# A change to a kernel

A Trainium2 kernel in raw Bass. Each change is traced through the code before it is run; then its result is given, and at the end why.

## The inputs

From the reference program:

~~~python
D_MODEL = 2048
BATCH = 1
SEQ = 256
DEPTH = 1
N_META = 16
RWKV_HEAD = 64
RWKV_HEADS = D_MODEL // RWKV_HEAD
RWKV_DIM = RWKV_HEADS * RWKV_HEAD
DECAY_LORA = 96
ICL_LORA = 96
GATE_LORA = 256
DECAY_SCALE = math.exp(-0.5)
GN_EPS = 64e-5
POOL_WINDOWS = (2, 4, 8, 16)
POOL_GROUPS = len(POOL_WINDOWS)
POOL_DIM = D_MODEL // 2
POOL_GROUP_DIM = POOL_DIM // POOL_GROUPS
N_BRANCHES = 2
RWKV_SPLITS = (RWKV_DIM, RWKV_DIM, RWKV_DIM, DECAY_LORA, ICL_LORA, GATE_LORA)
RWKV_COLS = sum(RWKV_SPLITS)
IN_COLS = RWKV_COLS + POOL_DIM + N_BRANCHES * D_MODEL
PEER_HEADS = 8
PEER_TOPK = 16
N_KEYS = 128
N_EXPERTS = N_KEYS * N_KEYS
PEER_KEY_DIM = 256
PEER_HALF = PEER_KEY_DIM // 2
PEER_BLOCK = 128
DN_ALPHA = (2.0 * DEPTH) ** 0.25
DN_BETA = (8.0 * DEPTH) ** -0.25
LN_EPS = 1e-5
kernel_name = 'hybrid_rwkv7_pool_peer_deepnorm'
_drawn_inputs = setup_inputs
def setup_inputs(seed: int = 0) -> dict:
    key = jax.random.key(seed)
    ks = iter(jax.random.split(key, 40))
    nrm = lambda shape, scale: jax.random.normal(next(ks), shape, jnp.float32) * scale
    uni = lambda shape, lo, hi: jax.random.uniform(next(ks), shape, jnp.float32, lo, hi)
    L, D = DEPTH, D_MODEL
    return {
        'x': nrm((BATCH, SEQ, D), 1.0),
        'meta_tokens': nrm((N_META, D), 1.0),
        'ln_in_g': 1.0 + nrm((D,), 0.05),
        'ln_in_b': nrm((D,), 0.05),
        'w_in': nrm((L, D, IN_COLS), D ** -0.5),
        'mu_shift': uni((L, RWKV_COLS), 0.0, 1.0),
        'w0': uni((L, RWKV_DIM), -4.0, 2.0),
        'w_w2': nrm((L, DECAY_LORA, RWKV_DIM), DECAY_LORA ** -0.5),
        'a0': nrm((L, RWKV_DIM), 0.5),
        'w_a2': nrm((L, ICL_LORA, RWKV_DIM), ICL_LORA ** -0.5),
        'w_g2': nrm((L, GATE_LORA, RWKV_DIM), GATE_LORA ** -0.5),
        'k_k': 0.85 + nrm((L, RWKV_DIM), 0.05),
        'k_a': 1.0 + nrm((L, RWKV_DIM), 0.05),
        'r_k': nrm((L, RWKV_HEADS, RWKV_HEAD), 0.1),
        'gn_g': 1.0 + nrm((L, RWKV_DIM), 0.05),
        'gn_b': nrm((L, RWKV_DIM), 0.05),
        'w_pool': nrm((L, POOL_GROUPS, POOL_GROUP_DIM, POOL_GROUP_DIM), POOL_GROUP_DIM ** -0.5),
        'pool_scale': 1.0 + nrm((L, POOL_DIM), 0.1),
        'b_gate': nrm((L, N_BRANCHES, D), 0.1),
        'w_branch_a': nrm((L, RWKV_DIM, D), RWKV_DIM ** -0.5),
        'w_branch_b': nrm((L, POOL_DIM, D), POOL_DIM ** -0.5),
        'w_out': nrm((L, D, D), DN_BETA * D ** -0.5),
        'ln1_g': 1.0 + nrm((L, D), 0.05),
        'ln1_b': nrm((L, D), 0.05),
        'w_q_peer': nrm((L, D, PEER_HEADS * PEER_KEY_DIM), D ** -0.5),
        'sub_keys': nrm((L, 2, N_KEYS, PEER_HALF), PEER_HALF ** -0.5),
        'u_table': nrm((L, N_EXPERTS, D), D ** -0.5),
        'v_table': nrm((L, N_EXPERTS, D), DN_BETA),
        'ln2_g': 1.0 + nrm((L, D), 0.05),
        'ln2_b': nrm((L, D), 0.05),
    }
def setup_inputs(seed=0):
    import zlib
    import numpy as np
    out = dict(_drawn_inputs(seed))
    spreads = {}
    factors = {}
    for name, (base, spread) in spreads.items():
        noise = np.random.default_rng([zlib.crc32(name.encode()), seed]).standard_normal(out[name].shape)
        drawn = base * np.exp(spread * noise) if base else spread * noise
        out[name] = __import__('jax').numpy.asarray(drawn.astype(out[name].dtype))
    for name, factor in factors.items():
        out[name] = (out[name] * factor).astype(out[name].dtype)
    return out
~~~

## The kernel

This version passes the check below. Parts that the changes do not touch are left out, as marked.

~~~python
import concourse.bass as bass
from concourse import mybir
from contextlib import ExitStack
import numpy as np
F32 = mybir.dt.float32
I32 = mybir.dt.int32
U32 = mybir.dt.uint32
F32R = mybir.dt.float32r
ALU = mybir.AluOpType
ACT = mybir.ActivationFunctionType
AX = mybir.AxisListType
P = 128
D = 2048
KT = D // P
META = 16
SEQ = 256
T = META + SEQ
TT = SEQ // P
HEAD = 64
PAIRS = D // P
CH = 64
NCH = 5
TP = NCH * CH
# ... lines 24 to 29 left out
LORA0 = 3 * D
POOL0 = LORA0 + DECAY_LORA + ICL_LORA + GATE_LORA
POOL_DIM = D // 2
# ... lines 33 to 35 left out
TOPK = 16
# ... lines 37 to 78 left out
def wait(eng, sem, value):
    if not isinstance(value, int) or value > 0:
        eng.wait_ge(sem, value)
def leading_bits(nc, high, x):
    return nc.vector.tensor_copy(high.bitcast(F32R), x)
def rest_bits(eng, low, x, high):
    return eng.tensor_tensor(low.bitcast(F32R), x, high, ALU.subtract)
def split(nc, high, low, x):
    leading_bits(nc, high, x)
    nc.vector.drain()
    return rest_bits(nc.vector, low, x, high)
def product(nc, out, wts, x, start, stop):
    (wh, wl), (xh, xl) = wts, x
    for n, (a, b) in enumerate(((wh, xh), (wh, xl), (wl, xh))):
        mm = nc.tensor.matmul(out, a.bitcast(F32R), b.bitcast(F32R), start=start and n == 0, stop=stop and n == 2)
    return mm
def input_stage(k, w):
    nc = k.nc
    with ExitStack() as ctx:
        xm = k.sb("x_meta", [META, D], ctx=ctx)
        gam = k.sb("ln_in_gamma", [P, D], ctx=ctx)
        bet = k.sb("ln_in_beta", [P, D], ctx=ctx)
        raw = k.sb("raw_vectors", [P, 2, P], ctx=ctx)
# ... lines 102 to 114 left out
        def _(sp):
# ... lines 116 to 118 left out
            sp.dma_start(gam[:], w["ln_in_g"].rearrange("(a d) -> a d", a=1).to_broadcast((P, D))).then_inc(s_gb, 16)
            sp.dma_start(bet[:], w["ln_in_b"].rearrange("(a d) -> a d", a=1).to_broadcast((P, D))).then_inc(s_gb, 16)
            sp.dma_start(k.const[:], w["consts"]).then_inc(s_const, 16)
            src = w["w_in"][0].rearrange("(k p) c -> p k c", p=P)
# ... lines 123 to 125 left out
        def _(pool):
            mu = w["mu_shift"][0, 0:3 * D].rearrange("(r c) -> r c", c=P)
            nc.gpsimd.memset(raw[:], 0.0).then_inc(s_zero, 1)
# ... lines 129 to 131 left out
            rows += [w["r_k"][0].rearrange("(r two) c -> r (two c)", two=2)]
# ... lines 133 to 135 left out
            for r in rows:
                done = 0
                while done < r.shape[0]:
                    n = min(r.shape[0] - done, P - at % P)
                    pool.dma_start(raw[at % P:at % P + n, at // P, :], r[done:done + n, :]).then_inc(s_raw, 16)
# ... lines 141 to 146 left out
        def _(dve):
            def rest_of_tile(i):
                _, n, t0 = (tiles[1:] + tiles[:1])[i]
                for q in range(4):
                    g = 4 * i + q + 1
                    dve.wait_ge(s_out, g)
                    rest_bits(nc.vector, k.hT[:, 4 * q:4 * q + 4, t0:t0 + n], tp[q][:, 0:4 * n].rearrange("p (k t) -> p k t", k=4),
# ... lines 154 to 187 left out
        def _(act):
# ... lines 189 to 192 left out
            for i, (_, n, t0) in enumerate(tiles[1:] + tiles[:1]):
                for q in range(4):
                    g += 1
                    act.wait_ge(s_turn, g)
                    nc.scalar.copy(k.hT_high[:, 4 * q:4 * q + 4, t0:t0 + n].bitcast(F32R),
                                   tp[(g - 1) % 4][:, 0:4 * n].rearrange("p (k t) -> p k t", k=4)).then_inc(s_out, 1)
        @block.tensor
        def _(pe):
            pe.wait_ge(s_const, 16)
            pe.wait_ge(s_raw, 16 * n_dma)
            nc.tensor.transpose(pv[:, 0:P], raw[:, 0, :], ident)
            nc.tensor.transpose(pv[:, P:2 * P], raw[:, 1, :], ident).then_inc(s_pv, 1)
            g = 0
            for i, (x, n, _) in enumerate(tiles[1:] + tiles[:1]):
                pe.wait_ge(s_h, i + 1)
                for q in range(4):
                    g += 1
                    if g > 4:
                        pe.wait_ge(s_rest, g - 4)
                    for j in range(4):
                        mm = nc.tensor.transpose(tp[(g - 1) % 4][:, j * n:(j + 1) * n],
                                                 x[:, (4 * q + j) * P:(4 * q + j + 1) * P], ident[0:n, 0:n])
                    mm.then_inc(s_turn, 1)
def lora_stage(k, w):
    nc = k.nc
    with ExitStack() as ctx:
        raw = k.lora_raw
        wh, wt = (k.sb(f"lora_weights{n}", [P, KT, POOL0 - LORA0], ctx=ctx) for n in ("_high", "_rest"))
        pp = [k.ps(f"lora_project{i}", [P, T], ctx) for i in range(len(k.lora_tiles))]
        s_w, s_split = k.s_lora_w, k.sem("lora_split")
        s_mm, s_own, s_mix = k.sem("lora_projected"), k.sem("lora_own"), k.sem("lora_mixed")
        block = ctx.enter_context(nc.Block())
        @block.tensor
        def _(pe):
            for g in range(4):
                pe.wait_ge(s_split, g + 1)
                for i, (c0, n) in enumerate(k.lora_tiles):
                    for kt in range(4 * g, 4 * g + 4):
                        mm = product(nc, pp[i][0:n, :], [x[:, kt, c0 - LORA0:c0 - LORA0 + n] for x in (wh, wt)],
                                     (k.hT_high[:, kt, :], k.hT[:, kt, :]), kt == 0, kt == KT - 1)
                    if g == 3:
                        mm.then_inc(s_mm, 1)
        @block.vector
        def _(dve):
            for g in range(4):
                dve.wait_ge(s_w[g], 16)
                split(nc, *(x[:, 4 * g:4 * g + 4, :] for x in (wh, wt, raw))).then_inc(s_split, 1)
            for i, (_, n) in enumerate(k.lora_tiles):
                dve.wait_ge(s_own, i + 1)
                nc.vector.scalar_tensor_tensor(out=k.lora[0:n, i, 1:T], in0=pp[i][0:n, 0:T - 1], scalar=k.mu_lora[0:n, i:i + 1],
                                               in1=k.lora[0:n, i, 1:T], op0=ALU.mult, op1=ALU.add).then_inc(s_mix, 1)
        @block.scalar
        def _(act):
            for i, (_, n) in enumerate(k.lora_tiles):
                act.wait_ge(s_mm, i + 1)
                nc.scalar.activation(k.lora[0:n, i, :], pp[i][0:n, :], ACT.Copy, scale=k.om_lora[0:n, i:i + 1]).then_inc(s_own, 1)
            for i, f in ((0, ACT.Tanh), (2, ACT.Sigmoid), (3, ACT.Sigmoid)):
                act.wait_ge(s_mix, i + 1)
# ... lines 251 to 266 stand in the diff
    nc = k.nc
    with ExitStack() as ctx:
        sb = lambda name, shape: k.sb(name, shape, ctx=ctx)
# ... lines 270 to 276 stand in the diff
        r, kx, v = two("r", [P, TP]), two("k", [P, TP]), two("v", [P, TP])
        sg, am, cs, csm = sb("decay_sigmoid", [P, TP]), sb("rate", [P, TP]), sb("decay_sum", [P, TP]), sb("decay_sum_prev", [P, TP])
        pe_, pi, pm = sb("decay_prod", [P, TP]), sb("decay_prod_inv", [P, TP]), sb("decay_prod_prev", [P, TP])
        kn, sq, rn = sb("k_for_norm", [P, TP]), sb("k_square", [P, TP]), sb("k_rnorm", [P, TP])
        k2, t1, rk = sb("k_mixed", [P, TP]), sb("k_scale", [P, TP]), sb("r_k_prod", [P, TP])
        gate, bon = three("gate", [P, SEQ]), three("bonus", [P, SEQ])
        ast, rst = two("A_st", [P, NCH, CH]), two("R_st", [P, NCH, CH])
        bst, kst, vst = (sb(n, [P, NCH, CH]) for n in ("B_st", "K_st", "V_st"))
        ends = two("chunk_decay", [P, NCH])
        lt, xs, zs = (sb(n, [P, NCH, CH]) for n in ("LT_st", "X_st", "Z_st"))
        mt, ys = two("MT_st", [P, NCH, CH]), two("Y_st", [P, NCH, CH])
        rbt, rkt, tok = two("RBT_st", [P, 4, CH]), two("RKT_st", [P, 4, CH]), two("BKV_by_token", [P, 3 * NCH - 2, CH])
        rhs, u, spc, s = sb("rhs", [P, CH]), sb("U", [P, CH]), sb("S_decayed", [P, CH]), two("S", [P, CH])
        yc, ysq, rstd = sb("y", [P, SEQ]), sb("y_square", [P, SEQ]), sb("y_rstd", [P, SEQ])
        pr = [k.ps(f"project{i}", [P, 512], ctx) for i in range(2)]
        low = k.ps("low_rank", [P, 512], ctx)
# ... lines 293 to 299 stand in the diff
                 "done", "zero", "rst")
        q = {n: k.sem(f"r_{n}") for n in names}
        n_zero = 9
        ones = k.const[:, C_ONES:C_ONES + P]
        turn = k.const[:, C_IST:C_IST + CH]
        heads = (slice(0, HEAD), slice(HEAD, P))
        real = slice(PAD, TP)
        rhs_ps, u_ps, mean_ps, var_ps = ch[0][:, 0:CH], ch[0][:, CH:2 * CH], ch[0][:, 256:512], ch[0][:, 0:256]
        s_ps, y_ps = ch[1][:, 0:CH], ch[1][:, P:P + SEQ]
        def mask(c0, n):
            return k.const[:, c0:c0 + CH].rearrange("p (c t) -> p c t", c=1).to_broadcast((P, n, CH))
        def by_head(out, wts, x, start=True, stop=True):
            for h in heads:
                mm = nc.tensor.matmul(out[h], wts[h], x[h], start=start, stop=stop)
            return mm
        def by_token(par, n, c):
            return tok[par][:, n * (NCH - 1) + c, :]
# ... lines 317 to 323 stand in the diff
                        units[name](i, p, p % 2)
        W = w["w_in"][0].rearrange("(k p) c -> p k c", p=P)
        Wg = w["w_g2"][0].rearrange("(j p) c -> p j c", p=P)
        block = ctx.enter_context(nc.Block())
        @block.sync
# ... lines 329 to 336 stand in the diff
                    sp.dma_start(dst, src).then_inc(q["lora_w"], 16)
        @block.gpsimd
        def _(pool):
            for t in (*r, *kx, *v, sg, am):
                nc.gpsimd.memset(t[:, 0:PAD], 0.0).then_inc(q["zero"], 1)
            nc.gpsimd.memset(eps[:], GN_EPS).then_inc(q["zero"], 1)
        @block.tensor
        def _(pe):
            at = [0]
            def f(n, b, par):
                for _ in range(n):
                    i, kt = divmod(at[0], KT)
                    u, kh = divmod(at[0], HK)
                    if kt == 0:
                        wait(pe, q["shifted"], b * 3 + i - 1)
                    if kh == 0:
                        wait(pe, q["split"], b * 6 + u + 1)
                    mm = product(nc, pr[(3 * par + i) % 2][:, 0:T], (wh[u % 3][:, kh, :], wt[u % 3][:, kh, :]),
                                 (k.hT_high[:, kt, :], k.hT[:, kt, :]), kt == 0, kt == KT - 1)
                    if kh == HK - 1:
                        mm.then_inc(q["project"], 1)
                    at[0] = (at[0] + 1) % (3 * KT)
            def lw(_, p, par):
                wait(pe, q["lora_w"], p * 48 + 48)
                wait(pe, q["tok"], p * 2)
                wait(pe, q["bonr"], p)
                nc.tensor.matmul(low[:, 0:T], ww2[:], k.lora[0:DECAY_LORA, 0, :], start=True, stop=True).then_inc(q["lora_mm"], 1)
            def la(_, p, par):
                wait(pe, q["sig"], p * 3 + 1)
                nc.tensor.matmul(low[:, 0:T], wa2[:], k.lora[0:ICL_LORA, 1, :], start=True, stop=True).then_inc(q["lora_mm"], 1)
            def lg(_, p, par):
                wait(pe, q["sig"], p * 3 + 2)
                for j in range(2):
                    mm = nc.tensor.matmul(low[:, 0:SEQ], wg2[:, j, :], k.lora[:, 2 + j, META:T], start=(j == 0), stop=(j == 1))
                mm.then_inc(q["lora_mm"], 1)
            def nm(_, p, par):
                wait(pe, q["sig"], p * 3 + 3)
                wait(pe, q["ksq"], p + 1)
                nc.tensor.matmul(low[:, 0:TP], ones, sq[:], start=True, stop=True).then_inc(q["norm"], 1)
            def bo(_, p, par):
                wait(pe, q["nroot"], p + 1)
                wait(pe, q["rk"], p + 1)
                nc.tensor.matmul(low[:, 0:SEQ], ones, rk[:, CH:TP], start=True, stop=True).then_inc(q["bonus"], 1)
            def gr(_, p, par):
                wait(pe, q["st"], p + 1)
                wait(pe, q["kst"], p + 1)
                wait(pe, q["Y"], p * LEVELS)
                for n, lhs, rh in ((0, bst, ast[par]), (1, ast[par], bst), (2, kst, ast[par])):
                    for c in range(NCH):
                        mm = by_head(inv[n][:, c * CH:(c + 1) * CH], lhs[:, c, :], rh[:, c, :])
                    mm.then_inc(q["gram"], 1)
            def rb(_, p, par):
                wait(pe, q["rst"], p + 1)
# ... lines 390 to 393 left out
            def rk_(_, p, par):
# ... lines 395 to 408 left out
            def Z(i, p, par):
# ... lines 410 to 416 left out
                mm.then_inc(q["Z"], 1)
            def W_(i, p, par):
                wait(pe, q["Zst"], p * 5 + i)
                wait(pe, q["Y"], p * LEVELS + i)
                if i == 1:
                    wait(pe, q["rbr"], p * 2 + 2)
                    wait(pe, q["mtr"], p + 1)
                if i < LEVELS - 1:
                    for c in chunks(i):
                        mm = by_head(inv[2][:, c * CH:(c + 1) * CH], ys[par][:, c, :], zs[:, c, :])
                    mm.then_inc(q["W"], 1)
                for c in chunks(i):
                    mm = by_head(inv[1][:, c * CH:(c + 1) * CH], zs[:, c, :], ys[par][:, c, :])
                mm.then_inc(q["WT"], 1)
            def r_(c, p, par):
                if c == 0:
                    wait(pe, q["Y"], p * LEVELS + LEVELS)
                    wait(pe, q["tok"], p * 2 + 2)
                    wait(pe, q["vsqrt"], p)
                mm = by_head(rhs_ps, mt[par][:, c, :], by_token(par, 2, c), stop=(c == 0))
                if c:
                    wait(pe, q["S"], p * 4 + c)
                    mm = by_head(rhs_ps, ast[par][:, c, :], s[c % 2], start=False)
                mm.then_inc(q["rhs"], 1)
                if c > 1:
                    output(c - 1, par)
            def output(c, par):
                y = y_ps[:, (c - 1) * CH:c * CH]
                by_head(y, s[c % 2], rst[par][:, c, :], stop=False)
                by_head(y, by_token(par, 2, c), rkt[par][:, c - 1, :], start=False, stop=False)
                by_head(y, u, rbt[par][:, c - 1, :], start=False).then_inc(q["Yo"], 1)
            def u_(c, p, par):
                wait(pe, q["rhsc"], p * 5 + c + 1)
                by_head(u_ps, ys[par][:, c, :], rhs).then_inc(q["U"], 1)
            def s_(c, p, par):
                wait(pe, q["Uc"], p * 5 + c + 1)
                if c < NCH - 1:
                    if c == 0:
                        wait(pe, q["Yc"], p)
                    by_head(s_ps, by_token(par, 1, c), by_token(par, 2, c), stop=False)
                    by_head(s_ps, by_token(par, 0, c), u, start=False).then_inc(q["Snew"], 1)
                else:
                    output(c, par)
            def gm(_, p, par):
                wait(pe, q["Yc"], p + 1)
                nc.tensor.matmul(mean_ps, ones, yc[:], start=True, stop=True).then_inc(q["mean"], 1)
            def gv(_, p, par):
                wait(pe, q["sqr"], p + 1)
                nc.tensor.matmul(var_ps, ones, ysq[:], start=True, stop=True).then_inc(q["var"], 1)
            schedule({"f": f, "lw": lw, "la": la, "lg": lg, "nm": nm, "bo": bo, "gr": gr, "rb": rb, "rk": rk_, "t": t,
                      "Z": Z, "W": W_, "r": r_, "u": u_, "s": s_, "gm": gm, "gv": gv})
        @block.scalar
# ... lines 469 to 476 stand in the diff
                if i == 0:
                    wait(act, q["rm"], p + 1)
                    wait(act, q["st"], p - 1)
                    wait(act, q["rst"], p - 1)
                wait(act, q["project"], p * 6 + 2 * i + 2)
                nc.scalar.activation(t[:, real], pr[(3 * par + i) % 2][:, 0:T], ACT.Copy, scale=cur[par][:, o:o + 1]).then_inc(q["own"], 1)
            def kn_(_, p, par):
                wait(act, q["shifted"], p * 3 + 3)
                wait(act, q["st"], p)
                nc.scalar.activation(kn[:], kx[par][:], ACT.Copy, scale=cur[par][:, V_KK:V_KK + 1])
                wait(act, q["norm"], p)
                nc.scalar.activation(sq[:], kx[par][:], ACT.Square, scale=cur[par][:, V_KK:V_KK + 1]).then_inc(q["ksq"], 1)
            def lw(_, p, par):
                wait(act, q["csum"], p)
                wait(act, q["lora_mm"], p * 3 + 1)
                nc.scalar.activation(sg[:, real], low[:, 0:T], ACT.Tanh, scale=0.5, bias=cur[par][:, V_W0H:V_W0H + 1]).then_inc(q["sig"], 1)
            def la(_, p, par):
                wait(act, q["st"], p)
                wait(act, q["lora_mm"], p * 3 + 2)
                nc.scalar.activation(am[:, real], low[:, 0:T], ACT.Tanh, scale=0.5, bias=cur[par][:, V_A0H:V_A0H + 1]).then_inc(q["sig"], 1)
            def lg(_, p, par):
                wait(act, q["done"], p - 2)
                wait(act, q["lora_mm"], p * 3 + 3)
                nc.scalar.copy(gate[p % 3][:], low[:, 0:SEQ]).then_inc(q["sig"], 1)
            def ex(_, p, par):
                wait(act, q["endc"], p)
                wait(act, q["rst"], p)
                wait(act, q["csum"], p + 1)
                nc.scalar.activation(pe_[:], cs[:], ACT.Exp, scale=-DECAY)
                nc.scalar.activation(pi[:], cs[:], ACT.Exp, scale=DECAY)
                nc.scalar.activation(pm[:], csm[:], ACT.Exp, scale=-DECAY).then_inc(q["exps"], 1)
            def nm(_, p, par):
                wait(act, q["st"], p)
                wait(act, q["norm"], p + 1)
                nc.scalar.activation(rn[:], low[:, 0:TP], ACT.Sqrt).then_inc(q["nroot"], 1)
            def ab(_, p, par):
                wait(act, q["shifted"], p * 3 + 3)
                wait(act, q["tok"], p * 2)
                nc.scalar.copy(vst[:], c3(v[par][:])).then_inc(q["vst"], 1)
            def t(j, p, par):
                wait(act, q["tok_mm"], p * 2 + j + 1)
                n = min(8, 3 * NCH - 2 - 8 * j) * CH
                dst = tok[par][:].rearrange("p a b -> p (a b)")[:, 8 * j * CH:8 * j * CH + n]
                nc.scalar.copy(dst, low[:, 0:n]).then_inc(q["tok"], 1)
            def r_(c, p, par):
                wait(act, q["rhs"], p * 5 + c + 1)
                nc.scalar.copy(rhs[:], rhs_ps).then_inc(q["rhsc"], 1)
            def u_(c, p, par):
                wait(act, q["U"], p * 5 + c + 1)
                nc.scalar.copy(u[:], u_ps).then_inc(q["Uc"], 1)
            def y(_, p, par):
                wait(act, q["done"], p)
                wait(act, q["Yo"], p * 4 + 4)
                nc.scalar.copy(yc[:], y_ps).then_inc(q["Yc"], 1)
            def gm(_, p, par):
                wait(act, q["center"], p + 1)
                nc.scalar.activation(ysq[:], yc[:], ACT.Square).then_inc(q["sqr"], 1)
            def gv(_, p, par):
                wait(act, q["done"], p)
# ... lines 536 to 549 stand in the diff
            def e(i, p, par):
                m = (V_MUR, V_MUK, V_MUV)[i]
                t = (r, kx, v)[i][par][:, PAD + 1:]
                wait(dve, q["own"], p * 3 + i + 1)
                n.scalar_tensor_tensor(out=t, in0=pr[(3 * par + i) % 2][:, 0:T - 1], scalar=cur[par][:, m:m + 1], in1=t,
                                       op0=ALU.mult, op1=ALU.add).then_inc(q["shifted"], 1)
            def la(_, p, par):
                wait(dve, q["sig"], p * 3 + 1)
                n.tensor_scalar(sg[:, real], sg[:, real], 0.5, 0.5, ALU.mult, ALU.add)
                d()
                n.tensor_tensor_scan(cs[:], k.const[:, C_SCAN:C_SCAN + TP], sg[:], 0.0, ALU.mult, ALU.add)
                wait(dve, q["sig"], p * 3 + 2)
                n.tensor_scalar(t1[:], am[:], cur[par][:, V_KAH:V_KAH + 1], cur[par][:, V_KAC:V_KAC + 1], ALU.mult, ALU.add)
                d()
                n.tensor_tensor(csm[:], cs[:], sg[:], ALU.subtract).then_inc(q["csum"], 1)
                n.tensor_tensor(k2[:], kx[par][:], t1[:], ALU.mult)
                d()
                n.scalar_tensor_tensor(out=rk[:], in0=r[par][:], scalar=cur[par][:, V_RK:V_RK + 1], in1=k2[:],
                                       op0=ALU.mult, op1=ALU.mult).then_inc(q["rk"], 1)
            def nm(_, p, par):
                wait(dve, q["nroot"], p + 1)
                n.tensor_scalar(rn[:], rn[:], 1e-12, None, ALU.max)
                d()
                n.reciprocal(rn[:], rn[:])
            def bo(_, p, par):
                wait(dve, q["bonus"], p + 1)
                n.tensor_tensor(bon[p % 3][:], low[:, 0:SEQ], v[par][:, CH:TP], ALU.mult).then_inc(q["bonr"], 1)
            def ab(_, p, par):
                wait(dve, q["exps"], p + 1)
                n.tensor_tensor(kst[:], c3(k2[:]), c3(pi[:]), ALU.mult).then_inc(q["kst"], 1)
                n.tensor_tensor(kn[:], kn[:], rn[:], ALU.mult)
                wait(dve, q["Yo"], (p - 1) * 4)
                n.tensor_tensor(rst[par][:], c3(r[par][:]), c3(pe_[:]), ALU.mult).then_inc(q["rst"], 1)
                d()
                n.scalar_tensor_tensor(out=k2[:], in0=am[:], scalar=1.0, in1=kn[:], op0=ALU.add, op1=ALU.mult)
                n.tensor_tensor(ast[par][:], c3(kn[:]), c3(pm[:]), ALU.mult)
                d()
                n.scalar_tensor_tensor(out=bst[:], in0=c3(k2[:]), scalar=-0.5, in1=c3(pi[:]), op0=ALU.mult, op1=ALU.mult).then_inc(q["st"], 1)
            def gr(_, p, par):
                n.tensor_copy(ends[par][:], pe_[:, CH - 1::CH]).then_inc(q["endc"], 1)
                wait(dve, q["gram"], p * 3 + 1)
                n.tensor_tensor(lt[:], c3(inv[0][:, 0:TP]), mask(C_SU, NCH), ALU.mult).then_inc(q["maskT"], 1)
                wait(dve, q["gram"], p * 3 + 2)
                n.tensor_tensor(xs[:], c3(inv[1][:, 0:TP]), mask(C_M1, NCH), ALU.mult).then_inc(q["lread"], 1)
                d()
                n.tensor_tensor(ys[par][:], lt[:], mask(C_LEV, NCH), ALU.mult)
                n.tensor_tensor(xs[:], xs[:], mask(C_IST, NCH), ALU.add).then_inc(q["X"], 1)
                d()
                n.tensor_tensor(ys[par][:], ys[par][:], mask(C_IST, NCH), ALU.add).then_inc(q["Y"], 1)
            def rb(_, p, par):
                wait(dve, q["gram2"], p * 2 + 1)
                n.tensor_tensor(rbt[par][:], c3(inv[0][:, 0:SEQ]), mask(C_IU, 4), ALU.mult).then_inc(q["rbr"], 1)
            def rk_(_, p, par):
                wait(dve, q["gram2"], p * 2 + 2)
                n.tensor_tensor(rkt[par][:], c3(inv[1][:, 0:SEQ]), mask(C_IU, 4), ALU.mult).then_inc(q["rbr"], 1)
                n.tensor_tensor(mt[par][:], c3(inv[2][:, 0:TP]), mask(C_SU, NCH), ALU.mult).then_inc(q["mtr"], 1)
            def Z(i, p, par):
                wait(dve, q["Z"], p * 5 + i)
                c0 = chunks(i).start
                n.tensor_tensor(zs[:, c0:], c3(inv[0][:, c0 * CH:TP]), mask(C_LEV + CH * i, NCH - c0), ALU.mult).then_inc(q["Zst"], 1)
            def W_(i, p, par):
                c0 = chunks(i).start
                add = slice(c0 * CH, TP)
                if i < LEVELS - 1:
                    wait(dve, q["W"], p * 4 + i)
                    n.tensor_tensor(xs[:, c0:], xs[:, c0:], c3(inv[2][:, add]), ALU.add).then_inc(q["X"], 1)
                wait(dve, q["WT"], p * 5 + i)
                n.tensor_tensor(ys[par][:, c0:], ys[par][:, c0:], c3(inv[1][:, add]), ALU.add).then_inc(q["Y"], 1)
            def r_(c, p, par):
                if 0 < c < NCH - 1:
                    n.tensor_scalar(spc[:], s[c % 2][:], ends[par][:, c:c + 1], None, ALU.mult)
            def s_(c, p, par):
                if c < NCH - 1:
                    d()
                    wait(dve, q["Snew"], p * 4 + c + 1)
                    end, new = ends[par][:, c:c + 1], s[(c + 1) % 2][:]
                    if c:
                        ins = n.scalar_tensor_tensor(out=new, in0=s_ps, scalar=end, in1=spc[:], op0=ALU.mult, op1=ALU.add)
                    else:
                        ins = n.tensor_scalar(new, s_ps, end, None, ALU.mult)
                    ins.then_inc(q["S"], 1)
                    d()
            def gm(_, p, par):
                n.tensor_copy(gcur[:], k.vec[:, V_GNG:V_GNB + 1, p])
                wait(dve, q["mean"], p + 1)
                n.scalar_tensor_tensor(out=yc[:], in0=mean_ps, scalar=-1.0 / HEAD, in1=yc[:], op0=ALU.mult, op1=ALU.add).then_inc(q["center"], 1)
            def ge(_, p, par):
                wait(dve, q["vsqrt"], p + 1)
                n.reciprocal(rstd[:], rstd[:])
                d()
                n.scalar_tensor_tensor(out=yc[:], in0=yc[:], scalar=gcur[:, 0:1], in1=rstd[:], op0=ALU.mult, op1=ALU.mult)
                d()
                n.scalar_tensor_tensor(out=yc[:], in0=yc[:], scalar=gcur[:, 1:2], in1=bon[p % 3][:], op0=ALU.add, op1=ALU.add)
                d()
# ... lines 644 to 650 stand in the diff
        nc.vector.bn_stats(stats[0:n, j, :], x[:, 512 * j:512 * (j + 1)])
    return norm_variance(nc, n, stats, mv, rs)
def norm_variance(nc, n, stats, mv, rs):
    nc.vector.drain()
    nc.vector.bn_aggr(mv[0:n, :], stats[0:n, :, :])
    nc.vector.drain()
    nc.vector.tensor_scalar(rs[0:n, 0:1], mv[0:n, 1:2], LN_EPS, None, ALU.add)
    nc.vector.drain()
    return nc.vector.reciprocal(rs[0:n, 1:2], rs[0:n, 0:1])
def norm_apply(nc, x, n, mv, rs, gamma, beta):
    y, t = rs[0:n, 2:3], rs[0:n, 3:4]
    nc.vector.drain()
    nc.vector.tensor_scalar(t, y, y, rs[0:n, 0:1], ALU.mult, ALU.mult)
    nc.vector.drain()
    nc.vector.tensor_scalar(t, t, -0.5, 1.5, ALU.mult, ALU.add)
    nc.vector.drain()
    nc.vector.tensor_tensor(y, y, t, ALU.mult)
    nc.vector.drain()
    nc.vector.tensor_scalar(x, x, mv[0:n, 0:1], y, ALU.subtract, ALU.mult)
    nc.vector.drain()
    nc.vector.tensor_tensor(x, x, gamma[0:n, :], ALU.mult)
    nc.vector.drain()
    return nc.vector.tensor_tensor(x, x, beta[0:n, :], ALU.add)
def row_broadcast(v):
    return v.rearrange("(a d) -> a d", a=1).to_broadcast((P, D))
def pool_stage(k, w):
    nc = k.nc
    groups, gd = len(POOL_WINDOWS), POOL_DIM // len(POOL_WINDOWS)
    gt = gd // P
    with ExitStack() as ctx:
        HK = KT // 2
        raw = k.sb("pool_weights", [P, KT, gd], ctx=ctx)
        wh, wt = ([k.sb(f"pool_weights{n}{i}", [P, KT, gd], ctx=ctx) for i in range(2)] for n in ("_high", "_rest"))
        wm = k.sb("pool_mix", [P, groups, gt, gd], ctx=ctx)
        uu = k.sb("pool_in", [P, 2, gt, T], ctx=ctx)
        sm = k.sb("pool_sums", [P, 2, gt, T], ctx=ctx)
        pd = k.sb("pooled", [P, 2, gt, SEQ], ctx=ctx)
        pu = [[k.ps(f"pool_u{i}{j}", [P, 512], ctx) for j in range(gt)] for i in range(2)]
        pm = [[k.ps(f"pool_m{i}{j}", [P, 512], ctx) for j in range(gt)] for i in range(2)]
        s_w, s_wm = [k.sem("pool_w0"), k.sem("pool_w1")], k.sem("pool_wm")
        s_split, s_rest = k.sem("pool_split"), k.sem("pool_rest")
        s_u, s_uc, s_pd, s_m, s_y = k.sem("pool_u"), k.sem("pool_uc"), k.sem("pool_d"), k.sem("pool_m"), k.sem("pool_y")
        src = w["w_in"][0].rearrange("(k p) c -> p k c", p=P)
        block = ctx.enter_context(nc.Block())
        @block.sync
        def _(sp):
            for g in range(groups):
                for h in range(2):
                    wait(sp, s_split, 2 * (g - 1) + h + 1)
                    sp.dma_start(raw[:, h * HK:(h + 1) * HK], src[:, h * HK:(h + 1) * HK, POOL0 + g * gd:POOL0 + (g + 1) * gd]).then_inc(s_w[h], 16)
                if g == 0:
                    for h in range(groups):
                        sp.dma_start(wm[:, h, :, :], w["w_pool"][0, h].rearrange("(j p) d -> p j d", p=P)).then_inc(s_wm, 16)
        @block.tensor
        def _(pe):
# ... lines 706 to 713 left out
            for g in range(groups):
                wait(pe, s_uc, gt * (g - 1))
                for j in range(gt):
                    for kt in range(KT):
                        if j == 0 and kt % HK == 0:
                            wait(pe, s_split, 2 * g + kt // HK + 1)
                        mm = product(nc, pu[g % 2][j][:, 0:T], [x[g % 2][:, kt, j * P:(j + 1) * P] for x in (wh, wt)],
# ... lines 721 to 728 left out
        def _(dve):
            def parts(g):
                wait(dve, s_u, gt * (g - 1))
                for h in range(2):
                    dve.wait_ge(s_w[h], 16 * g + 16)
                    split(nc, *(x[:, h * HK:(h + 1) * HK] for x in (wh[g % 2], wt[g % 2], raw))).then_inc(s_split, 1)
# ... lines 735 to 763 left out
        def _(act):
# ... lines 765 to 770 left out
            for g in range(groups):
                wait(act, s_pd, g - 1)
                for j in range(gt):
                    act.wait_ge(s_u, gt * g + j + 1)
                    nc.scalar.copy(uu[:, g % 2, j, :], pu[g % 2][j][:, 0:T]).then_inc(s_uc, 1)
# ... lines 776 to 778 left out
def merge_stage(k, w):
    nc = k.nc
    with ExitStack() as ctx:
        HK = KT // 2
        halves = [(n, h) for n, kts in enumerate((KT, KT, KT, KT // 2)) for h in range(kts // HK)]
        raw, wh, wt = ([k.sb(f"merge_w{n}{i}", [P, HK, P], ctx=ctx) for i in range(2)] for n in ("", "_high", "_rest"))
# ... lines 785 to 793 left out
        W = w["w_in"][0].rearrange("(k p) c -> p k c", p=P)
# ... lines 795 to 799 left out
        def _(sp):
            def load(m, first=False):
                col = 0 if first else sp.snap(m * (2 * P))
                for i in range(2):
                    for u, (n, h) in enumerate(halves):
# ... lines 805 to 809 left out
                        src, c0 = ((W, GATE0), (W, GATE0 + D), (A, 0), (B, 0))[n]
                        sp.dma_start(raw[at % 2][:], src[:, h * HK:(h + 1) * HK, bass.ds(col + (c0 + i * P), P)]).then_inc(s_w[at % 2], 16)
# ... lines 812 to 817 left out
        def _(pe):
            def step(m, first=False):
                for i in range(2):
                    if not first:
                        wait(pe, s_done[i], m)
                    for u, (n, h) in enumerate(halves):
# ... lines 824 to 828 left out
                        for kh in range(HK):
                            kt = h * HK + kh
                            mm = product(nc, ps[i][n][:, 0:SEQ], [x[(7 * i + u) % 2][:, kh, :] for x in (wh, wt)],
                                         [x[:, kt, :] for x in xs[n]], kt == 0, last and kh == HK - 1)
# ... lines 833 to 848 left out
        def _(dve):
            def parts(m, i, us, first=False):
                for u in us:
# ... lines 852 to 855 left out
                    split(nc, wh[at % 2][:], wt[at % 2][:], raw[at % 2][:]).then_inc(s_split, 1)
# ... lines 857 to 864 left out
            def keep(m, i):
# ... lines 866 to 871 left out
                rest_bits(nc.vector, k.mT[:, at, :].rearrange("p a t -> p (a t)"), g[:, 0, :], g[:, 1, :]).then_inc(s_done[i], 1)
# ... lines 873 to 888 left out
            split(nc, ya_high[:], ya_rest[:], k.yaT[:]).then_inc(s_y, 1)
# ... lines 890 to 894 left out
def out_stage(k, w):
    nc = k.nc
    NB = D // 512
    with ExitStack() as ctx:
        QK = KT // 4
        raw = k.out_raw
        wh, wt = ([k.sb(f"out_w{n}{i}", [P, QK, 512], ctx=ctx) for i in range(2)] for n in ("_high", "_rest"))
        gam, bet = (k.sb(f"ln1_{n}", [P, D], ctx=ctx)[:, :] for n in ("gamma", "beta"))
# ... lines 903 to 910 left out
        W = w["w_out"][0].rearrange("(k p) c -> p k c", p=P)
# ... lines 912 to 914 left out
        def _(sp):
            for n in range(NB):
                for q4 in range(4):
# ... lines 918 to 920 left out
                    sp.dma_start(raw[q4 % 2][:], W[:, q4 * QK:(q4 + 1) * QK, n * 512:(n + 1) * 512]).then_inc(s_w[q4 % 2], 16)
# ... lines 922 to 927 left out
        def _(pe):
            def step(m, first=False):
                for i in range(2):
                    if not first:
                        wait(pe, s_ev[i], m * TT)
                    for q4 in range(4):
                        wait(pe, s_split, m * 8 + 4 * i + q4 + 1)
                        for t in range(TT):
                            for kh in range(QK):
                                kt = q4 * QK + kh
                                mm = product(nc, ps[i][t][:], [x[:, kt, t * P:(t + 1) * P] for x in (k.mT_high, k.mT)],
                                             (wh[q4 % 2][:, kh, :], wt[q4 % 2][:, kh, :]), kt == 0, kt == KT - 1)
# ... lines 940 to 955 left out
        def _(dve):
            def parts(n, quarters):
                for q4 in quarters:
# ... lines 959 to 963 left out
                    split(nc, wh[q4 % 2][:], wt[q4 % 2][:], raw[q4 % 2][:]).then_inc(s_split, 1)
# ... lines 965 to 984 left out
        def _(act):
# ... lines 986 to 988 left out
            for t in range(TT):
                for q4 in range(4):
                    act.wait_ge(s_tp, t * 4 + q4 + 1)
                    nc.scalar.copy(k.h1T[:, 4 * q4:4 * q4 + 4, t * P:(t + 1) * P], tp[q4][:].rearrange("p (j t) -> p j t", t=P)).then_inc(s_tc, 1)
def route_peer_stage(k, w, out):
# ... lines 994 to 1002 left out
    with ExitStack() as ctx:
        sb = lambda name, shape, dt=F32: k.sb(name, shape, dt, ctx=ctx)
        wt = [k.query_raw, [sb(f"query_w1{i}", [P, KT, P]) for i in range(2)]]
# ... lines 1006 to 1014 left out
        ef, ex = sb("expert_sides", [P, 2, TT, TOPK]), sb("expert_f", [P, TT, TOPK])
        gsum, grec = sb("gate_sum", [P, HEADS, TT]), sb("gate_rsum", [P, HEADS, TT])
        ur = [sb(f"up_rows{i}", [P, D]) for i in range(RU)]
        vr = [sb(f"down_rows{i}", [P, D]) for i in range(RV)]
# ... lines 1019 to 1021 left out
        gam, bet = sb("ln2_gamma", [P, D]), sb("ln2_beta", [P, D])
        y = sb("ln2_y", [P, D])
# ... lines 1024 to 1036 left out
        W = w["w_q_peer"][0].rearrange("(k p) c -> p k c", p=P)
# ... lines 1038 to 1048 left out
        def _(sp):
            sp.dma_start(keys[:], w["sub_keys"][0].rearrange("s k c -> k s c")).then_inc(s_key_in, 16)
            for h in range(1, HEADS):
                for i in range(2):
# ... lines 1053 to 1055 left out
                    sp.dma_start(wt[h % 2][i][:], W[:, :, col:col + P]).then_inc(s_wq[h % 2][i], 16)
# ... lines 1057 to 1084 left out
        def _(pe):
# ... lines 1086 to 1089 left out
            def query(h, part, parts):
                for m in range(2 * KT * part // parts, 2 * KT * (part + 1) // parts):
# ... lines 1092 to 1096 left out
                    mm = nc.tensor.matmul(pq[i][:, 0:SEQ], wt[h % 2][i][:, kt, :], k.h1T[:, kt, :], start=(kt == 0), stop=(kt == KT - 1))
# ... lines 1098 to 1139 left out
        def _(act):
            act.wait_ge(s_key_turn, 1)
            nc.scalar.copy(kT[:], pt[:, 0:2 * P].rearrange("p (s c) -> p s c", s=2)).then_inc(s_key, 1)
            def query(h):
                for i in range(2):
# ... lines 1145 to 1147 left out
                    nc.scalar.copy(qT[i][:], pq[i][:, 0:SEQ]).then_inc(s_q, 1)
            def score(h):
                for i in range(2):
# ... lines 1151 to 1153 left out
                    nc.scalar.copy(sc[:, :, i, :], pk[i][:, 0:TT * P].rearrange("p (t k) -> p t k", t=TT)).then_inc(s_s, 1)
            def exps(h):
# ... lines 1156 to 1168 left out
            exps(0)
# ... lines 1170 to 1172 left out
            for u in range(UNITS):
                g, r = divmod(u, PER_HEAD)
                if r == 2 and g + 1 < HEADS:
                    exps(g + 1)
# ... lines 1177 to 1191 left out
        def _(dve):
# ... lines 1193 to 1208 left out
            def route(h):
# ... lines 1210 to 1238 left out
                v.scalar_tensor_tensor(out=ex[:], in0=ef[:, 0], scalar=float(N_KEYS), in1=ef[:, 1], op0=ALU.mult, op1=ALU.add)
                d()
                v.tensor_copy(k.idx[:, :, h, :], ex[:]).then_inc(s_idx, 1)
# ... lines 1242 to 1300 left out
def program(nc, w, out):
    ctx = ExitStack()
    with ctx:
# ... lines 1304 to 1307 left out
        k.h = k.sb("h", [P, TT, D])
        k.vec = k.sb("vectors", [P, NVEC, PAIRS])
# ... lines 1310 to 1314 left out
        with ExitStack() as front:
# ... lines 1316 to 1319 left out
            with ExitStack() as early:
                k.lora_raw = k.sb("lora_weights", [P, KT, POOL0 - LORA0], ctx=early)
                k.s_lora_w = [k.sem(f"lora_w{g}") for g in range(4)]
# ... lines 1323 to 1340 left out
_INS = ["x", "meta_tokens", "ln_in_g", "ln_in_b", "w_in", "mu_shift", "w0", "w_w2", "a0", "w_a2", "w_g2", "k_k", "k_a", "r_k",
        "gn_g", "gn_b", "w_pool", "pool_scale", "b_gate", "w_branch_a", "w_branch_b", "w_out", "ln1_g", "ln1_b", "w_q_peer",
        "sub_keys", "u_table", "v_table", "ln2_g", "ln2_b"]
def kernel(**inputs):
# ... lines 1345 to 1352 left out
    out = nc.dram_tensor("out", (1, SEQ, D), F32, kind="ExternalOutput").ap()
# ... lines 1354 to 1356 left out
~~~

## The check

Each version is built for the chip and then run in the instruction-level simulator with its race detector on. The run must end, and the outputs must be finite and agree with the reference within bounds. A version can fail by a data race, a semaphore race, a deadlock, NaN or inf, wrong values, a read of memory that it has not written, or a refusal by the build. The simulator fills memory that was never written with NaN and refuses most reads of bytes that still belong to an earlier tile.

## Change 1, to the kernel above

~~~diff
--- before.py
+++ after.py
@@ -251,16 +251,16 @@
                 n = k.lora_tiles[i][1]
                 nc.scalar.activation(k.lora[0:n, i, :], k.lora[0:n, i, :], f)
 ORDER = (
-    ("sp", 0), ("cv", 0), ("gr", 0), ("r", 0), ("t", 0), ("f", 6),
-    ("sp", 1), ("u", 0), ("rb", 0), ("s", 0), ("rk", 0), ("t", 1), ("kn", 0), ("f", 6),
-    ("sp", 2), ("r", 1), ("Z", 1), ("u", 1), ("lw", 0), ("f", 6), ("e", 0),
-    ("s", 1), ("W", 1), ("r", 2), ("Z", 2), ("u", 2), ("la", 0), ("f", 6),
-    ("sp", 3), ("s", 2), ("W", 2), ("r", 3), ("Z", 3), ("u", 3), ("lg", 0), ("f", 6),
+    ("sp", 1), ("cv", 0), ("gr", 0), ("r", 0), ("t", 0), ("sp", 2), ("f", 6),
+    ("u", 0), ("rb", 0), ("s", 0), ("rk", 0), ("t", 1), ("kn", 0), ("f", 6),
+    ("r", 1), ("Z", 1), ("u", 1), ("lw", 0), ("sp", 3), ("f", 6), ("e", 0),
+    ("s", 1), ("W", 1), ("r", 2), ("Z", 2), ("u", 2), ("la", 0), ("sp", 4), ("f", 6),
+    ("s", 2), ("W", 2), ("r", 3), ("Z", 3), ("u", 3), ("lg", 0), ("sp", 5), ("f", 6),
     ("ex", 0), ("s", 3), ("W", 3), ("r", 4), ("Z", 4), ("u", 4), ("nm", 0), ("f", 6), ("e", 1),
-    ("sp", 4), ("s", 4), ("W", 4), ("Z", 5), ("bo", 0), ("yc", 0), ("f", 4),
-    ("ab", 0), ("sp", 5), ("W", 5), ("gm", 0), ("f", 4), ("gv", 0), ("f", 4), ("ge", 0), ("e", 2),
+    ("s", 4), ("W", 4), ("Z", 5), ("bo", 0), ("yc", 0), ("ahead", 0), ("f", 4),
+    ("ab", 0), ("W", 5), ("gm", 0), ("f", 4), ("gv", 0), ("f", 4), ("ge", 0), ("e", 2),
 )
-STAGE = {"sp": 0, "cv": 0, "f": 0, "e": 0, "kn": 1, "lw": 1, "la": 1, "lg": 1, "ex": 1, "nm": 1, "bo": 1, "ab": 1,
+STAGE = {"ahead": -1, "sp": 0, "cv": 0, "f": 0, "e": 0, "kn": 1, "lw": 1, "la": 1, "lg": 1, "ex": 1, "nm": 1, "bo": 1, "ab": 1,
          "gr": 2, "rb": 2, "rk": 2, "Z": 2, "W": 2, "t": 2,
          "r": 3, "u": 3, "s": 3, "yc": 3, "gm": 3, "gv": 3, "ge": 3}
 def rwkv_stage(k, w):
@@ -270,7 +270,7 @@
         two = lambda name, shape: [sb(f"{name}{i}", shape) for i in range(2)]
         three = lambda name, shape: [sb(f"{name}{i}", shape) for i in range(3)]
         HK = KT // 2
-        raw = two("w_in", [P, HK, P])
+        raw = three("w_in", [P, HK, P])
         wh, wt = three("w_in_high", [P, HK, P]), three("w_in_rest", [P, HK, P])
         ww2, wa2, wg2 = sb("w_decay2", [DECAY_LORA, P]), sb("w_rate2", [ICL_LORA, P]), sb("w_gate2", [P, 2, P])
         cur, gcur, eps = two("pair_vectors", [P, NVEC]), sb("pair_norm_vectors", [P, 2]), sb("group_norm_eps", [P, 1])
@@ -293,7 +293,7 @@
         inv = [k.ps(f"invert{i}", [P, 512], ctx) for i in range(3)]
         ch = [k.ps(f"chain{i}", [P, 512], ctx) for i in range(2)]
         c3 = lambda t, n=CH: t.rearrange("p (c t) -> p c t", t=n)
-        names = ("w_in0", "w_in1", "high", "split", "lora_w", "project", "own", "shifted", "rm", "lora_mm", "sig", "csum", "exps",
+        names = ("w_in0", "w_in1", "w_in2", "high", "split", "lora_w", "project", "own", "shifted", "rm", "lora_mm", "sig", "csum", "exps",
                  "ksq", "norm", "nroot", "rk", "bonus", "bonr", "st", "kst", "vst", "endc", "gram",
                  "maskT", "lread", "mtr", "gram2", "rbr", "tok_mm", "tok", "X", "Y", "Z", "Zst", "WT", "W",
                  "rhs", "rhsc", "U", "Uc", "Snew", "S", "Yo", "Yc", "mean", "center", "sqr", "var", "vsqrt",
@@ -317,7 +317,7 @@
         def chunks(i):
             return range(1 if (1 << i) >= META else 0, NCH)
         def schedule(units):
-            for b in range(PAIRS + 3):
+            for b in range(-1, PAIRS + 3):
                 for name, i in ORDER:
                     p = b - STAGE[name]
                     if name in units and 0 <= p < PAIRS:
@@ -329,8 +329,8 @@
         def _(sp):
             for b in range(PAIRS):
                 for u in range(6):
-                    wait(sp, q["split"], b * 6 + u - 1)
-                    sp.dma_start(raw[u % 2][:], W[:, u % 2 * HK:u % 2 * HK + HK, b * P + u // 2 * D:b * P + u // 2 * D + P]).then_inc(q[f"w_in{u % 2}"], 16)
+                    wait(sp, q["split"], b * 6 + u - 2)
+                    sp.dma_start(raw[u % 3][:], W[:, u % 2 * HK:u % 2 * HK + HK, b * P + u // 2 * D:b * P + u // 2 * D + P]).then_inc(q[f"w_in{u % 3}"], 16)
                 wait(sp, q["lora_mm"], b * 3)
                 for dst, src in ((ww2[:], w["w_w2"][0][:, b * P:(b + 1) * P]), (wa2[:], w["w_a2"][0][:, b * P:(b + 1) * P]),
                                  (wg2[:], Wg[:, :, b * P:(b + 1) * P])):
@@ -469,8 +469,8 @@
         def _(act):
             def sp_(u, b, par):
                 wait(act, q["project"], b * 6 + u - 2)
-                wait(act, q[f"w_in{u % 2}"], b * 48 + 16 * (u // 2) + 16)
-                nc.scalar.copy(wh[u % 3][:].bitcast(F32R), raw[u % 2][:]).then_inc(q["high"], 1)
+                wait(act, q[f"w_in{u % 3}"], b * 32 + 16 * (u // 3) + 16)
+                nc.scalar.copy(wh[u % 3][:].bitcast(F32R), raw[u % 3][:]).then_inc(q["high"], 1)
             def e(i, p, par):
                 o = (V_OMR, V_OMK, V_OMV)[i]
                 t = (r, kx, v)[i][par]
@@ -536,14 +536,14 @@
                 wait(act, q["var"], p + 1)
                 nc.scalar.activation(rstd[:], var_ps, ACT.Sqrt, scale=1.0 / HEAD, bias=eps[:, 0:1]).then_inc(q["vsqrt"], 1)
             wait(act, q["zero"], n_zero)
-            schedule({"sp": sp_, "e": e, "kn": kn_, "lw": lw, "la": la, "lg": lg, "ex": ex, "nm": nm, "ab": ab, "t": t, "r": r_, "u": u_,
+            schedule({"ahead": sp_, "sp": sp_, "e": e, "kn": kn_, "lw": lw, "la": la, "lg": lg, "ex": ex, "nm": nm, "ab": ab, "t": t, "r": r_, "u": u_,
                       "yc": y, "gm": gm, "gv": gv})
         @block.vector
         def _(dve):
             d, n = nc.vector.drain, nc.vector
             def sp_(u, b, par):
                 wait(dve, q["high"], b * 6 + u + 1)
-                rest_bits(nc.vector, wt[u % 3][:], raw[u % 2][:], wh[u % 3][:]).then_inc(q["split"], 1)
+                rest_bits(nc.vector, wt[u % 3][:], raw[u % 3][:], wh[u % 3][:]).then_inc(q["split"], 1)
             def cv(_, p, par):
                 d()
                 n.tensor_copy(cur[par][:], k.vec[:, :, p]).then_inc(q["rm"], 1)
@@ -644,7 +644,7 @@
                 wait(dve, q["sig"], p * 3 + 3)
                 n.tensor_tensor(k.yaT[:, p, :], yc[:], gate[p % 3][:], ALU.mult).then_inc(q["done"], 1)
             wait(dve, q["zero"], n_zero)
-            schedule({"sp": sp_, "cv": cv, "e": e, "la": la, "nm": nm, "bo": bo, "ab": ab, "gr": gr, "rb": rb, "rk": rk_,
+            schedule({"ahead": sp_, "sp": sp_, "cv": cv, "e": e, "la": la, "nm": nm, "bo": bo, "ab": ab, "gr": gr, "rb": rb, "rk": rk_,
                       "Z": Z, "W": W_, "r": r_, "s": s_, "gm": gm, "ge": ge})
 def norm_stats(nc, x, n, stats, mv, rs):
     for j in range(4):
~~~

### Trace

1. Hunks, in order.
- `ORDER` and `STAGE`: `sp` 1..5 move earlier in the body. `sp` 0 becomes `("ahead", 0)` at stage -1.
- `raw` goes from two to three tiles of [P, 8, 128] fp32.
- `names` gains `"w_in2"`.
- `schedule` starts at b = -1.
- The sync loop indexes `raw[u % 3]` and `w_in{u % 3}`, and waits `split` at b*6+u-2.
- Scalar `sp_` waits `b * 32 + 16 * (u // 3) + 16` and reads `raw[u % 3]`.
- The scalar unit table gains `"ahead": sp_`.
- Vector `sp_` reads `raw[u % 3]`.
- The vector unit table gains `"ahead": sp_`.

2. Which calls does `schedule` make? At b=-1, `p = b - STAGE[name]` is 0 only for `ahead`, so scalar and vector run sp_(0, 0, 0). The tensor table has no `ahead`, so nothing happens there. At b=0 come sp 1..5 of pair 0, then ahead with p=1. At b=15 ahead gives p=16, which `0 <= p < PAIRS` rejects. Each engine therefore sees units 0..5 of pairs 0..15 once and in increasing order, so the `high` and `split` counts still number the units correctly.

3. Do the DMA counts match? Per pair, u=0 and 3 go to w_in0, u=1 and 4 to w_in1, u=2 and 5 to w_in2, so each semaphore gains 32. Pair 0 u=0 waits 16, and u=3 waits 0+16+16=32. Pair 1 u=0 waits 48. Pair 15 u=5 waits 480+32=512, which is the final total of 16*32. These agree.

4. Can two DMAs be in flight on one semaphore, which the Trainium skill's DMA page warns lets an early completion fill the count? The DMA for u waits `split` >= b*6+u-2. The slot's previous unit is global number b*6+u-3, whose split brings the count to b*6+u-2. Vector did that split after `high`, and scalar raised `high` after waiting the full DMA count. Pair 1 u=0 (global 6) waits split 4, reached by global unit 3 in slot 0. Six is a multiple of three, so slots carry across pairs. Both the scalar and vector reads of the slot are over before the overwrite, and one DMA per semaphore is outstanding.

5. Are `wh[u % 3]` and `wt[u % 3]` free? Scalar waits `project` >= b*6+u-2, raised by the last product of global unit b*6+u-3. For ahead of pair 1 that is project 4, unit 3 of pair 0, the last reader of slot 0. Vector's `wt` write follows `high`, which follows that wait. Vector's earlier read of `wh` is covered too, since the tensor engine waits `split` before the products. Closed.

6. Does any moved unit wait on something later in `ORDER`? The f trips are 6,6,6,6,6,6,4,4,4 = 48, with unit boundaries at 8, 16, 24, 32, 40.
- sp 1 needs project b*6-1, the previous pair's unit 4, ended in its seventh f (40).
- sp 2 needs b*6, all of the previous pair.
- sp 3 needs b*6+1: unit 0 ends at kt 7, in the second f, and sp 3 stands before the third.
- sp 4 needs unit 1, which ends in the third f (18), and sp 4 follows it.
- sp 5 needs unit 2, ended by the fourth f exactly at 24. sp 5 follows it.
- ahead needs unit 3 (32), ended by the sixth f (36). ahead follows it.

7. Does f get its splits in time? The first f uses unit 0, split by ahead. The second reaches kt 11 and needs unit 1 (sp 1). The third reaches 17 and needs unit 2 (sp 2). The fifth starts unit 3 (sp 3). The sixth starts unit 4 (sp 4), and the eighth starts unit 5 (sp 5). All come earlier in the list. The `shifted` waits at kt 0 are untouched: i=1 needs b*3, i=2 needs b*3+1, from e 0, after the third f and before `at[0]` reaches 32.

8. The sync queue is where ahead could close a cycle: the DMA for pair b+1 u=0 stands behind `wait(sp, q["lora_mm"], b * 3)`. That count is reached by lg of pair b-1, at stage 1, so in iteration b, in the fifth `ORDER` line, before ahead in the seventh. That lg needs `sig`, from scalar la in the fourth line. lw needs `lora_w` (b-1)*48+48, issued in sync iteration b-1. At b=0 the wait is 0, and at b=1 it is 3, from lg of pair 0. Then u=0 also waits split b*6+4, which is sp 3. Nothing in that chain waits on ahead, so no cycle.

9. Does moving sp off the start of a body expose `cv`? It overwrites `cur[par]`, last used by pair b-2 in iteration b-1. Scalar's last reader there is la, and vector `la` waited `sig` p*3+2 for it. Vector's own reads precede `d()`. `cur` is then read by e 0 after `rm`. On vector, sp 2 and sp 3 stand between cv and e 0 even at b=0, so the pointer scalar is not stale.

10. Vector read-after-write that leaned on an sp between: `reciprocal(rn, rn)` in nm is read in ab by `kn*rn`, with no drain printed between. Before, at b=1, e 1, sp 4, bo and the `kst` product stood between. Now e 1, bo, the ahead rest_bits and `kst` do. At b=15 ahead is absent, but e 1, W 4, Z 5, bo and `kst` remain. The Trainium skill's VectorE page says one intervening op removes the stale read, so this holds. W 4 to W 5 on `ys` has Z 5, bo and ab between. `spc` and `s` have their own `d()`. The rest_bits output `wt` is never read by vector.

11. Did other overwrites lean on a moved wait? `kst` is rewritten in ab after `bonus`, raised by the tensor engine behind gr, t 0 and t 1 of the earlier pair. e 0 waits `st` and `rst` itself, ex waits `endc`, and nm waits `st`. `pr` reuse rests on `shifted`. None needs the position of sp.

12. Legality and space. The scalar copy still writes a float32r view, and rest_bits has two SBUF inputs on all partitions. Growth is 4096 bytes per partition. The stage's printed tiles come to about 100 KiB. `h`, `hT`, `hT_high`, `yaT` and `lora` add about 70 KiB against roughly 208. Some persistent allocations are left out, so no full total can be formed. One more semaphore is small against the 256 on the core, of which some are reserved.

13. No fault was found. The riskiest new access is the DMA of pair b+1 u=0 into `raw[0]` while pair b is still running. `wait(sp, q["split"], b * 6 + u - 2)` closes it, and step 8 shows it is reachable. What remains is unseen space. The forecast is a pass.

Verdict before the run: it passes the check (chance of passing: 90 in 100).

### Result

The version failed with a data race.

~~~text
RaceCondition: Single-core race (core 0)
READ(k_rnorm) without proper synchronization with prior op WRITE(k_rnorm) which is DVE instruction #88, but this READ is only synchronized with DVE instructions through #87.
Prior Instruction I-10049 : DVE Reciprocal out=[dt.float32@k_rnorm_set:[[320, 128], [1, 320]]] in=[dt.float32@k_rnorm_set:[[320, 128], [1, 320]]] 
Current Instruction I-10058 : DVE TensorTensor out=[dt.float32@k_for_norm_set:[[320, 128], [1, 320]]] in=[dt.float32@k_for_norm_set:[[320, 128], [1, 320]], dt.float32@k_rnorm_set:[[320, 128], [1, 320]]] op=AluOpType.mult 
~~~

## Trying a fix

The message says that DVE's read of `k_rnorm` (`kn*rn` in `ab`) is ordered only through DVE instruction #87, while `reciprocal`, in `nm`, is #88. Step 10 met this pair and relied on intervening ops, which the detector does not count as ordering.

In the old list, at kt 32 the sixth `f` waited for the split of `sp` 4, which followed `nm` on vector; the tensor engine then ran `bo`, so `bonus` ordered the reciprocal. Moving `("sp", 4)` before `nm` broke that chain. At b=1 stage 2 is absent; counting each wait, I-10049 to I-10058 likely fit it.

A repair must order this pair. A `d()` directly before the read does so in every iteration and keeps the new order. The other printed vector pairs have drains or semaphore chains.

~~~diff
--- before.py
+++ after.py
@@ -578,4 +578,5 @@
                 wait(dve, q["exps"], p + 1)
                 n.tensor_tensor(kst[:], c3(k2[:]), c3(pi[:]), ALU.mult).then_inc(q["kst"], 1)
+                d()
                 n.tensor_tensor(kn[:], kn[:], rn[:], ALU.mult)
                 wait(dve, q["Yo"], (p - 1) * 4)
~~~

The new `d()` stands after the reciprocal on the same engine and before its read, so #88 is finished whatever `sp` does. It takes no semaphore, no count and no space, and it cannot close a cycle, since it waits only for earlier vector work. The remaining risk is another pair that leaned on the old place of `sp` and that this race hid, most likely across left-out waits. A recount of the printed vector code shows none, so a pass is likely. Chance of passing: 88 in 100.

The patched version passed the check.

The run confirms that one `d()` before the read clears the race and exposes no further one; the patched version was not run on a chip. It cures the fault with real order and keeps the whole change. The drain also waits for the `kst` product just before it. The 32 in the try counts `at[0]`; `kt` itself is 0 at that trip. A `d()` directly after `reciprocal` in `nm` would serve too. That b=1 is the failing body remains likely.

## Why change 1 failed

The rule behind the message is that program order on DVE does not order a read after a write; a drain or a chain of semaphores must. Before the change no drain protected these lines either, only the chain through the tensor engine. The Trainium skill's VectorE page agrees that program order alone is not enough, but measured that one intervening op removes the stale read. By that measurement a chip would likely read correctly, so mainly the checker objects.

The trace in hindsight. Step 10 named the exact pair, `reciprocal(rn, rn)` and `kn*rn`, "with no drain printed between", then closed it because "one intervening op removes the stale read, so this holds". That is a chip measurement. It was assumed to satisfy the race detector too, which asks for a drain or a semaphore chain. Step 9 leaned on the same measurement for `cur`, and step 10 did so again for `ys`; there the chains from `rm` to `own` and from `Y` to `WT` give the order.

The printed code showed the loss. Step 7 placed unit 4's start in the sixth `f`, but did not set that against the old `ORDER`. Step 11, whose "None needs the position of sp" speaks of overwrites, recorded what `bonus` carries for `kst` and never asked what it carried for the read of `rn`. Step 10 also stopped at b=15; in b=16 pair 15 has neither e 1 nor ahead, only W 4, Z 5, bo and `kst`. The chain through `split` needs an `f`, so it never covered that body; whether W 4 and Z 5 ordered the pair there rests on the waits of the tensor engine's `Z`, which are left out. The `d()` of the patched version covers that body as well. The queue, slot and count steps, 2 to 6 and 8, recount correctly.

To carry over. When a reordering moves an instruction whose increment another engine waits on, check each undrained Vector write and read around its old place. Find the semaphore chain that ordered them in every body, the first and last ones with absent stages included, and do not count intervening ops as order for the race detector.
